# A change to a kernel

A Trainium2 kernel in raw Bass. Each change is traced through the code before it is run; then its result is given, and at the end why.

## The inputs

From the reference program:

~~~python
D_MODEL = 1024
BATCH = 1
SEQ = 256
DEPTH = 2
N_MIXERS = 2
N_A_LAYERS = (DEPTH + 1) // 2
N_B_LAYERS = DEPTH // 2
ATT_HEADS = 16
ATT_KV_HEADS = 4
HEAD_DIM = D_MODEL // ATT_HEADS
GROUP = ATT_HEADS // ATT_KV_HEADS
IDX_HEADS = 8
IDX_DIM = 64
TOPK_MAX = 256
Q_BLOCK = 128
ROPE_THETA = 10000.0
Q_COLS = ATT_HEADS * HEAD_DIM
KV_COLS = ATT_KV_HEADS * HEAD_DIM
IQ_COLS = IDX_HEADS * IDX_DIM
IK_COLS = IDX_DIM
IW_COLS = IDX_HEADS
IN_COLS = Q_COLS + 2 * KV_COLS + IQ_COLS + IK_COLS + IW_COLS
RWKV_HEAD = 64
RWKV_HEADS = D_MODEL // RWKV_HEAD
DECAY_LORA = 64
ICL_LORA = 64
GATE_LORA = 160
LNX_EPS = 64e-5
D_FF = 4 * D_MODEL
NORM_EPS = 1e-6
N_MIXERS_2 = 4
CONV_WIDTH = 3
CONV_DIM = D_MODEL
DIL_WINDOWS = (128, 512, 2048)
DIL_RATES = (1, 4, 16)
DIL_HEADS = 8
DIL_HEAD_DIM = D_MODEL // DIL_HEADS
DIL_DIM = DIL_HEADS * DIL_HEAD_DIM
SWA_HALF = 128
SWA_Q_HEADS = 16
SWA_KV_HEADS = 4
SWA_HEAD_DIM = 64
SWA_DIM = SWA_Q_HEADS * SWA_HEAD_DIM
DIFF_HEADS = 8
def setup_inputs(seed=0):
    out = dict(first_inputs(seed))
    for name, value in second_inputs(seed + 1).items():
        if name != "x":
            out[name + "_2"] = value
    return out
def setup_inputs(seed=0):
    import zlib
    import numpy as np
    out = dict(_drawn_inputs(seed))
    spreads = {}
    factors = {'rwkv_w1': 8.0,
     'rwkv_w2': 8.0,
     'rwkv_a0': 3.184,
     'rwkv_a1': 3.501,
     'rwkv_a2': 3.645,
     'rwkv_k_k': 4.519,
     'rwkv_k_a': 4.311,
     'rwkv_r_k': 3.441,
     'rwkv_lnx_w': 7.426,
     'rwkv_lnx_b': 7.47,
     'norm_g_2': 5.55,
     'final_g_2': 2.829}
    for name, (base, spread) in spreads.items():
        noise = np.random.default_rng([zlib.crc32(name.encode()), seed]).standard_normal(out[name].shape)
        drawn = base * np.exp(spread * noise) if base else spread * noise
        out[name] = __import__('jax').numpy.asarray(drawn.astype(out[name].dtype))
    for name, factor in factors.items():
        out[name] = (out[name] * factor).astype(out[name].dtype)
    return out
~~~

## The kernel

This version passes the check below. Parts that the changes do not touch are left out, as marked.

~~~python
from contextlib import ExitStack
import numpy as np
import concourse.bass as bass
from concourse import mybir
F32 = mybir.dt.float32
F32R = mybir.dt.float32r
BF16 = mybir.dt.bfloat16
ACT = mybir.ActivationFunctionType
ALU = mybir.AluOpType
AX = mybir.AxisListType
P = 128
SEQ = 256
TILES = SEQ // P
D = 1024
KT = D // P
# ... lines 16 to 38 left out
PARAM_COLS = 232
# ... lines 40 to 44 left out
CHUNKS = SEQ // CHUNK
DECAY_SCALE = -float(np.exp(-0.5))
LNX_EPS = 64e-5
LORA, GLORA = 64, 160
GHALF = GLORA // 2
DIL_HEADS, DIL_HD, DIL_GROUPS = 8, 128, 3
DIL_RATES, DIL_HALF = (1, 4, 16), (64, 64, 64)
STREAM = {}
_at = 0
for _name, _blocks in (("dsa", 4), ("dsa_out", 2), ("mlp0", 16), ("rkv", 6), ("rwkv_out", 2), ("mlp1", 16),
                       ("conv", 8), ("conv_out", 2), ("dil", 16), ("dil_out", 2)):
    STREAM[_name] = _at
    _at += _blocks * PER_BLOCK
def rope_rows(dim, rows):
    inv = (1.0 / (np.float32(ROPE_THETA) ** (np.arange(0, dim, 2, dtype=np.float32) / np.float32(dim)))).astype(np.float32)
    ang = np.arange(SEQ, dtype=np.float32)[None, :] * inv[:, None]
    cos, sin = np.cos(ang), np.sin(ang)
    both = np.stack([np.concatenate([cos, cos]), np.concatenate([-sin, sin])], 1)
    return np.tile(both, (rows // dim, 1, 1)).astype(np.float32)
def rope_sines(dim, rows):
    half = rope_rows(dim, dim)[dim // 2:, 1]
    return np.tile(half, (2 * rows // dim, 1))
def dil_order():
    tile, far, near, low = np.meshgrid(np.arange(TILES), np.arange(TILES), np.arange(32), np.arange(2), indexing="ij")
    return (P * far + 4 * near + 2 * tile + low).reshape(-1)
def dil_keys(i):
    own = slice(i * P, (i + 1) * P)
    return (0, slice(0, SEQ), 0), (1, own, SEQ), (2, own, SEQ + P)
def shape_constants():
    p = np.arange(P)
    t = np.arange(SEQ)
    ident = np.eye(P, dtype=np.float32)
    row = p[:, None] % CHUNK
    col = np.arange(CHUNK)[None, :]
    strict, incl = row < col, row <= col
    block16, block32 = (row // 16 == col // 16), (row // 32 == col // 32)
    cross_mask = np.concatenate([strict & block32 & ~block16, strict & ~block32], 1)
    head_ones = np.kron(np.eye(2), np.ones((RN, RN)))
    in_half = np.arange(P) % 64
    head_of = np.zeros((P, 2, 32), np.float32)
    rows_of = np.zeros((P, 2, 2, P), np.float32)
    for par in range(2):
        for h in range(2):
            head_of[h * RN:(h + 1) * RN, par, 2 * par + h] = 1.0
            for s in range(2):
                rows_of[:, s, par, h * RN:(h + 1) * RN] = (in_half == 32 * s + 2 * par + h)[:, None]
    parts = {
        "ident": ident,
        "ones": np.ones((P, P), np.float32),
        "rope64": rope_rows(HD, P),
        "sin64": rope_sines(HD, P),
        "swap": ident[p // HD * HD + (p + HD // 2) % HD],
        "rope128": rope_rows(DIL_HD, P)[:, :, dil_order()],
        "unit": (row == col).astype(np.float32),
        "minus_unit": -(row == col).astype(np.float32),
        "own_mask": -(strict & block16).astype(np.float32),
        "cross_mask": -cross_mask.astype(np.float32),
        "key_mask": -strict.astype(np.float32),
        "read_mask": incl.astype(np.float32),
        "head_ones": head_ones.astype(np.float32),
        "keep": np.tile((t % CHUNK != 0).astype(np.float32), (P, 1)),
        "head_of": head_of,
        "rows_of": rows_of,
    }
    causal = np.where(t[None, None, :] <= (p[:, None, None] + P * np.arange(TILES)[None, :, None]), 0.0, NEG)
    at = dil_order()
    dil = np.zeros((P, TILES, BLOCK))
    for i in range(TILES):
        for g, keys, first in dil_keys(i):
            q, k, r = at[P * i:P * (i + 1), None], at[None, keys], DIL_RATES[g]
            seen = ((q - k) % r == 0) & (np.abs(q - k) <= DIL_HALF[g] * r)
            dil[:, i, first:first + seen.shape[1]] = np.where(seen, 0.0, 1.0)
    parts_bf = {"shut_bf": NEG * ident, "causal": causal, "dil_mask": dil, "unseen": (causal < 0).astype(np.float32)}
    return parts, parts_bf
def program(nc, A, out):
    parts, parts_bf = shape_constants()
    with ExitStack() as keep:
        def sem(name):
            return keep.enter_context(nc.semaphore(name))
        def room(stack):
# ... lines 125 to 137 stand in the diff
                return plan(room(s))
        def scan_temps(t, u):
            return dict(tok=t(f"tok{u}", [P, 8, P]), aw=t(f"aw{u}", [P, 8, 2, CHUNK]), reads=t(f"reads{u}", [P, 8, 2, CHUNK]),
                        cross=t(f"cross{u}", [P, 2, 8, CHUNK]), keys=t(f"keys{u}", [P, 8, CHUNK]),
                        n=t(f"n{u}", [P, 8, CHUNK]), m=t(f"m{u}", [P, 8, CHUNK]), q=t(f"q{u}", [P, 8, CHUNK]))
        def ring_plan(t):
            temps = dict(cross=t("cross0", [P, 2, 8, CHUNK]), n=t("n0", [P, 8, CHUNK]), m=t("m0", [P, 8, CHUNK]),
                         aw=t("aw0", [P, 8, 2, CHUNK]), tok=t("tok0", [P, 8, P]))
            gated = t("glora", [P, PAIRS, SEQ])
            temps.update(q=t("q0", [P, 8, CHUNK]), keys=t("keys0", [P, 8, CHUNK]), reads=t("reads0", [P, 8, 2, CHUNK]))
            return temps, gated
        scan_a, glora = scope(ring_plan)
        w_hi = sb("w_hi", [P, RING, GRAN], F32R)
        w_lo = sb("w_lo", [P, RING, GRAN], F32R)
        X = sb("X", [P, TILES, D])
        n_const = sum(int(np.prod(v.shape[1:])) for v in parts.values())
        n_const_bf = sum(int(np.prod(v.shape[1:])) for v in parts_bf.values()) - TILES * SEQ
        const = sb("const", [P, n_const])
# ... lines 156 to 161 stand in the diff
            n = int(np.prod(v.shape[1:]))
            view[name] = const[:, at:at + n]
            at += n
        at = 0
        for name, v in parts_bf.items():
            n = int(np.prod(v.shape[1:]))
            if at < n_const_bf:
                view[name] = const_bf[:, at:at + n]
            at += n
        sum0, sum1, total, rstd, mid_sum, mid_rest, gained0, gained1, mid_rstd, square_sum, square_rstd = (stat[:, 2 * n:2 * n + 2] for n in range(11))
        warm = [stat[:, 22:23], stat[:, 23:24], stat[:, 24:25]]
        diag = per_head[:, :].rearrange("p (i t) -> p i t", i=TILES)
        swap = view["swap"]
        ident, shut_bf, ones, unit = view["ident"], view["shut_bf"], view["ones"], view["unit"]
        rope64 = view["rope64"].rearrange("p (a t) -> p a t", a=2)
        sin64 = view["sin64"]
        tables64 = const[:, 2 * P:2 * P + 3 * SEQ].rearrange("p (a t) -> p a t", a=3)
        rope128 = view["rope128"].rearrange("p (a t) -> p a t", a=2)
        causal = view["causal"].rearrange("p (i s) -> p i s", i=TILES)
        dil_mask = view["dil_mask"].rearrange("p (i s) -> p i s", i=TILES)
        minus_unit, own_mask, key_mask, read_mask, head_ones = (view[n] for n in ("minus_unit", "own_mask", "key_mask", "read_mask", "head_ones"))
        cross_mask = view["cross_mask"].rearrange("p (m t) -> p m t", m=2)
        head_of = view["head_of"].rearrange("p (a h) -> p a h", a=2)
        rows_of = view["rows_of"].rearrange("p (s a m) -> p s a m", s=2, a=2)
        def xn_plan(t):
            t("xn_under", [P, 3 * KT * SEQ])
            return t("xn", [P, TILES, D])
        xn = scope(xn_plan)
        def mixer_plan(t):
            g2 = t("g2", [GHALF, 2, D])
            t("act_hi0_lo0_under", [P, 2 * KT * SEQ])
            return dict(g2=g2, vT=t("vT", [P, PAIRS, SEQ]), a=t("a", [P, PAIRS, SEQ]))
        mixer = scope(mixer_plan)
        scan = [scan_a, scope(lambda t: scan_temps(t, 1))]
        act_f = sb("act_f", [P, KT, SEQ])
        act_hi, act_lo = [], []
        for u in range(2):
            act_hi.append(sb(f"act_hi{u}", [P, KT, SEQ], F32R))
            act_lo.append(sb(f"act_lo{u}", [P, KT, SEQ], F32R))
        def dsa_plan(t):
            return dict(
                qT=t("qT", [P, HEADS // 2, SEQ]), kT=t("kT", [P, KV_HEADS, SEQ]),
                k_rot=t("k_rot", [P, 2, SEQ]),
                qiT=t("qiT", [P, IDX_HEADS // 2, SEQ]), ki_rot=t("ki_rot", [P, 2, SEQ]),
                v=t("v", [P, TILES, KV_COLS]), wi=t("wi", [P, TILES, IDX_HEADS]),
                xs=t("xs", [P, 2, BLOCK]), rot=t("rot", [P, 2, BLOCK]),
                relu=t("relu", [P, 4, BLOCK]), score=t("score", [P, TILES, SEQ]),
                top8=t("top8", [P, TILES, 8]), bias=t("sel_bias", [P, TILES, SEQ], BF16),
                p=t("probs", [P, 2, GROUP, SEQ]), pT=t("probsT", [P, 2, TILES, BLOCK]),
                mx=t("mx", [P, 2, GROUP]), nb=t("nb", [P, 2, GROUP]), den=t("den", [P, 2, GROUP]),
                rden=t("rden", [P, 2, GROUP]),
                w_idx=t("w_idx", [P, KT, HD + IDX_HEADS]), w_idx_hi=t("w_idx_hi", [P, KT, HD + IDX_HEADS], F32R),
                w_idx_lo=t("w_idx_lo", [P, KT, HD + IDX_HEADS], F32R), wiT=t("wiT", [P, SEQ]),
                unseen=t("unseen", [P, TILES, SEQ], BF16),
            )
        def mlp_plan(t):
            return dict(relu=t("ff_relu", [P, 2, BLOCK]), sq=t("ff_sq", [P, 2, BLOCK]),
                        mod_w=t("mod_w", [P, 3, D]),
                        mod_all=t("mod_all", [P, 3 * D]),
                        hi=t("ff_hi", [P, 2, 4, SEQ], F32R), lo=t("ff_lo", [P, 2, 4, SEQ], F32R))
        def rwkv_plan(t):
            over = dict(rr=t("rr", [P, PAIRS, SEQ]), k=t("k_r", [P, PAIRS, SEQ]), bk=t("bk", [P, PAIRS, CHUNKS, 2, CHUNK]),
                        uv=t("uv", [P, PAIRS, CHUNKS, 2, RN]), gmid=t("gmid", [GHALF, 2, SEQ]), pc=t("pc", [P, PAIRS, CHUNKS]),
                        v_mean=t("v_mean", [P, PAIRS, CHUNKS]))
            flat = over["bk"][:, :, :, :, :].rearrange("p a c s t -> p (a c s t)")
            over["ka"] = flat[:, 2 * D:4 * D].rearrange("p (a t) -> p a t", t=SEQ)
            over["raw_kk"] = flat[:, 0:2 * D].rearrange("p (a t) -> p a t", t=SEQ)
            over["kk_square"] = over["ka"]
            free = over["uv"][:, :, :, :, :].rearrange("p a c s t -> p (a c s t)")
            over["f_w"], over["f_a"] = (free[:, 2 * D * n:2 * D * (n + 1)].rearrange("p (k t) -> p k t", t=SEQ) for n in range(2))
            over["y"], over["g"] = over["bk"][:, :, :, 0, :], over["bk"][:, :, :, 1, :]
            with ExitStack() as s:
                t2 = room(s)
                over.update(hT=t2("hT", [P, KT, SEQ + 1]), xx=t2("xx", [P, KT, SEQ]),
                            w1=t2("w1", [P, KT, LORA]), a1=t2("a1", [P, KT, LORA]),
                            mid=t2("mid", [P, SEQ]), g1=t2("g1", [P, KT, GLORA]))
                t2("w2a2_under", [P, 7 * D - KT * (2 * SEQ + 1 + 2 * LORA + GLORA) - SEQ])
                over["w2a2"] = t2("w2a2", [P, D])
            for n in ("kk", "pinv", "cum", "sg"):
                over[n] = t(n, [P, PAIRS, SEQ])
# ... lines 242 to 255 left out
        S = scope(dsa_plan)
# ... lines 257 to 263 left out
        def column(first, n=KT):
            return pcol[:, first:first + n]
# ... lines 266 to 287 left out
        turned, f_ready = sem("turned"), sem("f_ready")
# ... lines 289 to 322 left out
        PE_STEPS = ("own", "tok", "square", "keys", "reads", "grow1", "fourth", "grow2", "eighth", "grow3", "kept",
                    "half", "grow4", "taken", "whole", "grow5", "solved", "y", "gain", "flow", "carry")
        DVE_STEPS = ("own", "turned", "cross", "grow0", "square_t", "keys", "reads", "grow1", "fourth_t", "grow2", "grow3",
                     "grow3_t", "grow4", "grow4_t", "grow5", "u", "w", "gain", "flow", "carry")
# ... lines 327 to 361 left out
        def _(sp):
# ... lines 363 to 448 left out
        def _(pool):
            def root(n, i):
                pool.wait_ge(sums_full, TILES * n + i + 1)
                pool.tensor_tensor(rstd[:, i:i + 1], total[:, i:i + 1], half_neg[:, i:i + 1], ALU.pow).then_inc(rstd_ready, 1)
# ... lines 453 to 466 left out
            def mid_root():
                pool.wait_ge(mid_total, 2)
                pool.tensor_tensor(mid_rstd, mid_sum, half_neg[:, :], ALU.pow).then_inc(mid_rooted, 1)
# ... lines 470 to 575 left out
            pool.memset(half_neg[:, :], -0.5).then_inc(filled, 1)
# ... lines 577 to 593 left out
        def _(act):
# ... lines 595 to 634 left out
            def init():
                act.dma_start(pcol[:, :], A["params"]).then_inc(params_loaded, 16)
                act.wait_ge(filled, 1)
                act.activation(warm[0], half_neg[:, 0:1], ACT.Silu)
# ... lines 639 to 645 left out
            def dsa():
# ... lines 647 to 678 left out
                act.activation(c_col[:, :], COND, ACT.Silu).then_inc(cond_ready, 1)
# ... lines 680 to 708 left out
                act.activation(warm[0], c_col[:, 0:1], ACT.Exp)
# ... lines 710 to 823 left out
            def rwkv_in():
# ... lines 825 to 863 left out
                def keep_a(half):
# ... lines 865 to 867 left out
                    for pair in range(4 * half, 4 * half + 4):
                        kept = act.activation(R["ka"][:, pair, :], mixer["a"][:, pair, :], ACT.Identity, bias=less_k_a[:, pair:pair + 1], scale=K_A[:, pair:pair + 1])
# ... lines 870 to 982 left out
            def rwkv_out():
# ... lines 984 to 998 left out
                act.activation(warm[1], ones[:, 0:1], ACT.Sqrt)
# ... lines 1000 to 1058 left out
            def dilated():
# ... lines 1060 to 1090 left out
                for n in range(4):
# ... lines 1092 to 1102 left out
                    if n == 1:
                        act.activation(warm[2], c_col[:, 0:1], ACT.Exp)
# ... lines 1105 to 1131 left out
        def _(dve):
# ... lines 1133 to 1222 left out
            def dsa():
# ... lines 1224 to 1249 left out
                dve.tensor_scalar(less_k_a[:, :], K_A, -1.0, 1.0, ALU.mult, ALU.add).then_inc(less_ready, 1)
# ... lines 1251 to 1398 left out
            def weigh_mod(l, n, k):
# ... lines 1400 to 1404 left out
                if isinstance(k, int) and k == 0:
                    dve.tensor_scalar(total, part, c_col[:, 0:1], None, ALU.mult).then_inc(mod_used[n], 1)
                else:
                    dve.wait_ge(mod_used[n], k + KT * l)
                    c = c_col[:, k:k + 1] if isinstance(k, int) else c_col[:, bass.ds(k, 1)]
# ... lines 1410 to 1480 left out
            def modulation(l):
                dve.wait_ge(mod_full, 4 * l + 2)
                dve.tensor_tensor(mod_col[:, l, :], bank[(1, 3)[l]][:, 0:2 * KT], B_MOD[l], ALU.add).then_inc(mod_ready, 1)
            def mod_gain(l):
                dve.wait_ge(mod_ready, 4 * l + 1)
                dve.scalar_tensor_tensor(gain[:, l, :], mod_col[:, l, KT:2 * KT], 1.0, NORM2[l], ALU.add, ALU.mult).then_inc(mod_ready, 1)
# ... lines 1487 to 1619 left out
            def scan_loop():
# ... lines 1621 to 1626 left out
                for it in range(SCAN_TURNS):
# ... lines 1628 to 1696 left out
                    for u in range(2):
# ... lines 1698 to 1700 left out
                        product(u, "gain")
# ... lines 1702 to 1769 left out
            def conv():
                base = STREAM["conv"]
                dve.wait_ge(mod_ready, 4)
                scale_turned(5, 0, act_f, gain[:, 0, :], f_ready, mod_col[:, 0, 0:KT], LATE_TURN)
                scale_turned(5, 1, act_f, gain[:, 0, :], f_ready, mod_col[:, 0, 0:KT], LATE_TURN)
# ... lines 1775 to 1777 left out
                for b in range(2, 4):
                    scale_turned(5, b, act_f, gain[:, 0, :], f_ready, mod_col[:, 0, 0:KT], LATE_TURN)
# ... lines 1780 to 1838 left out
            def dilated():
                base = STREAM["dil"]
                dve.wait_ge(mod_ready, 6)
                scale_and_split(6, 6, gain[:, 1, :], mod_col[:, 1, 0:KT], "dil")
# ... lines 1843 to 1928 left out
        def _(pe):
# ... lines 1930 to 2079 left out
            def wake(n):
                for _ in range(n):
# ... lines 2082 to 2085 left out
            def dsa():
# ... lines 2087 to 2113 left out
                pe.matmul(bank[5][:, 0:SEQ], ones, per_head[:, :], start=True, stop=True).then_inc(side_full, 1)
# ... lines 2115 to 2314 left out
            def fill(n, b):
                for _ in range(n):
                    pe.matmul(bank[b][:, 0:SEQ], ones, const[:, 0:SEQ], start=True, stop=True)
            def mod_columns(l, part):
# ... lines 2319 to 2325 left out
                for k in range(KT * part, KT * (part + 1)):
                    mm = pe.matmul(bank[(1, 3)[l]][:, k:k + 1], M["mod_all"][:, k * P:(k + 1) * P], ones[:, 0:1], start=True, stop=True)
                mm.then_inc(mod_full, 1)
            def mod_gate(n, banks=(5, 3)):
                at = 2 * D + n * BLOCK
                pe.matmul(bank[banks[n]][:, :], ones, M["mod_all"][:, at:at + BLOCK], start=True, stop=True).then_inc(mod_full, 1)
# ... lines 2332 to 2580 left out
                    return mm
                def chunk(t, c):
                    return lambda at, pair: t[at, pair, c * CHUNK:(c + 1) * CHUNK]
                def states(c):
                    return (lambda at, pair: R["g"][at, pair, 0, :]) if c == 1 else lambda at, pair: R["state"][at, c - 2, pair, :]
                for u in range(2):
                    pe.wait_ge(sc_dve[u], at_dve(SCAN_TURNS - 1, "flow"))
                    pe.wait_ge(sc_act[u], at_act(SCAN_TURNS - 1, "y"))
                for c in range(1, CHUNKS):
                    if c > 1:
                        pe.wait_ge(chain_ready, c - 1)
                    if c < CHUNKS - 1:
                        chunk_products(c - 1, chunk(R["kk"], c), states(c)).then_inc(chain_full, 1)
                    if c == 1:
                        for u in range(2):
                            pe.wait_ge(sc_dve[u], at_dve(SCAN_TURNS - 1, "carry"))
                    if c > 2:
                        pe.wait_ge(y_ready, c - 2)
                    chunk_products(2 + c % 2, states(c), chunk(R["rr"], c)).then_inc(y_full, 1)
                    if c == 2:
                        pe.wait_ge(y_sq, 2)
                        head_sums(6, R["sg"], TOKENS[0]).then_inc(var_full, 1)
                pe.wait_ge(rw_inverse, 2)
                spread_tile(0).then_inc(spread_full, 1)
                for c in range(2, CHUNKS):
                    pe.wait_ge(y_sq, c + 1)
                    sums = head_sums(7, R["sg"], slice(c * CHUNK, (c + 1) * CHUNK))
                sums.then_inc(var_full, 1)
                pe.wait_ge(y_ready, CHUNKS - 1)
                fill(5, 0)
                for n in range(2):
                    if n == 0:
                        for j in range(2):
                            gs = tuple(STREAM["rwkv_out"] + 2 * j + k for k in range(2))
                            entering_tokens(gs, act_hi[0], act_lo[0], (2 * j, 2 * j + 1), (bank[0][:, :],), (0,),
                                            (mix_hi, 12 + j + 1), (mix_lo, 12 + j + 1))
                            if j == 0:
                                pe.wait_ge(rw_inverse, 3)
                                spread_tile(1).then_inc(spread_full, 1)
                        for q in range(PER_BLOCK):
                            g = STREAM["rwkv_out"] + q
                            pe.wait_ge(mix_lo, 14 + q // 2 + 1)
                            token_tile(1, g % RING, act_hi[0], act_lo[0], (2 * q, 2 * q + 1), BLOCK, bank[1][:, :], q == 0,
                                       q == PER_BLOCK - 1).then_inc(granule_used, 1)
                        continue
                    for q in range(PER_BLOCK):
                        g = STREAM["rwkv_out"] + PER_BLOCK * n + q
                        token_granule(g, g % RING, act_hi[0], act_lo[0], (2 * q, 2 * q + 1), BLOCK,
                                      (bank[2][:, :], bank[3][:, :]), q == 0, q == PER_BLOCK - 1)
                        if q == 0:
                            mlp_turn(1, 0)
            def conv():
                base = STREAM["conv"]
                hi, lo = act_hi[0], act_lo[0]
                pe.wait_ge(up_relu, 4 * FF_STEPS)
                fill(2, 1)
                mod_columns(1, 0)
                turn_scaled(2, xn, LATE_TURN)
                mod_columns(1, 1)
                for half in range(2):
                    for n, (left, count) in enumerate(((conv_x, 1), (conv_t, 1), (conv_b, 1), (conv_z, 2))):
                        if half:
                            pe.wait_ge(left, count)
                        for q in range(PER_BLOCK):
                            if n == 1 and half == q == 0:
                                pe.wait_ge(mod_ready, 5)
                            g = base + 16 * half + 4 * n + q
                            if n == half == 0:
                                entering_features(g, g % RING, hi, lo, q, (bank[0], bank[1]), (act_hi_ready, 4 * 4 + q + 1), (act_lo_ready, 4 * 4 + q + 1))
                            else:
                                feature_granule(g, g % RING, hi, lo, q, (bank[2 * n], bank[2 * n + 1]))
                pe.wait_ge(conv_x, 2)
                pe.wait_ge(conv_t, 2)
                out_linear("conv_out", 5, 1, by_tile=True)
            def dilated():
                base = STREAM["dil"]
                hi, lo = act_hi[0], act_lo[0]
                pe.wait_ge(mod_used[2], 2 * KT)
                def gates():
                    mod_gate(0)
# ... lines 2661 to 2666 stand in the diff
                    token_halves(0, (base + PER_BLOCK * 12) % RING, hi, lo, 0, bank[0], range(2))
                def pair(it):
                    for n in range(2):
                        pe.wait_ge(rope_x, it * 4 + (7 + 2 * n))
                        if n == 1:
                            pe.wait_ge(mod_ready, 8)
                        for q in range(PER_BLOCK):
                            if isinstance(it, int) and it == n == 0:
                                entering_features(base + q, (base + q) % RING, hi, lo, q, (bank[0], bank[1]), (act_hi_ready, 4 * 6 + q + 1),
                                                  (act_lo_ready, 4 * 6 + q + 1))
                            else:
                                feature_granule(number(base, 4 * n + q, it), (base + 4 * n + q) % RING, hi, lo, q, (bank[2 * n], bank[2 * n + 1]),
                                                held=begin_gates if isinstance(it, int) and it == 5 and n == 1 and q == PER_BLOCK - 1 else None)
                pair(0)
                with pe.Fori(1, 5) as it:
                    pair(it)
                pair(5)
                for n in range(4):
                    if n < 2:
                        pe.wait_ge(rope_x, 31 + 2 * n)
                    else:
                        pe.wait_ge(vz_copied, 2 * (n - 1))
                    if n < 3:
                        for q in range(PER_BLOCK):
                            halves_granule(base + PER_BLOCK * (12 + n) + q, hi, lo, q, [bank[2 * (n % 2) + i] for i in range(TILES)], 2 if n == q == 0 else 0)
                units = DIL_HEADS * TILES
                def logits(u):
                    h, i, scores = u // TILES, u % TILES, bank[u % 4]
                    if u >= 4:
                        pe.wait_ge(p_ready, 8 + u - 3)
                    pe.matmul(scores[:, :], shut_bf, dil_mask[:, i, :], start=True, stop=False, skip_group_check=True)
                    for g, keys, first in dil_keys(i):
                        q, n = g * DIL_HEADS + h, keys.stop - keys.start
                        mm = pe.matmul(scores[:, first:first + n], L["qk"][:, q, i * P:(i + 1) * P],
                                       L["qk"][:, DIL_GROUPS * DIL_HEADS + q, keys], start=False, stop=True, skip_group_check=True)
                    mm.then_inc(s_full, 1)
                def turn_probs(u):
                    pe.wait_ge(probs_sum, 2 * u + 2)
                    if u >= 2:
                        pe.wait_ge(pT_ready_act, KV_HEADS + u - 1)
                    for s in range(TILES):
                        mm = pe.transpose(bank[4 + u % 2][:, s * P:(s + 1) * P], LA["p"][:, u % 2, s * P:(s + 1) * P], ident)
                    mm.then_inc(pT_full, 1)
                def values(u):
                    h, slot = u // TILES, u % 2
                    pe.wait_ge(pT_ready_act, KV_HEADS + u + 1)
                    if u >= 2:
                        pe.wait_ge(o_ready, u - 1)
                    for s in range(TILES):
                        mm = pe.matmul(bank[6 + slot][:, 0:P], LA["pT"][:, slot, s, :], L["v"][:, s, h * P:(h + 1) * P], start=s == 0, stop=s == TILES - 1)
                    mm.then_inc(o_full, 1)
                for q in range(PER_BLOCK):
                    g = base + PER_BLOCK * 15 + q
                    halves_granule(g, hi, lo, q, [bank[2 + i] for i in range(TILES)])
                    if q == 1:
                        pe.wait_ge(vz_copied, 6)
                        pe.wait_ge(rope_done, 30)
                        logits(0)
                        logits(1)
                turn_probs(0)
                pe.wait_ge(vz_copied, 7)
                logits(2)
                turn_probs(1)
                pe.wait_ge(vz_copied, 8)
                logits(3)
                values(0)
                for u in range(2, units):
                    if u + 2 < units:
                        logits(u + 2)
                    values(u - 1)
                    turn_probs(u)
                    if u >= units - 3:
                        turn_heads(u - units + 3)
                values(units - 1)
                out_linear("dil_out", 7, by_tile=True, at=4, behind=lambda: turn_heads(3))
            init()
            dsa()
            mlp(0)
            rwkv_in()
            rwkv_mid()
# ... lines 2747 to 2778 left out
~~~

## The check

Each version is built for the chip and then run in the instruction-level simulator with its race detector on. The run must end, and the outputs must be finite and agree with the reference within bounds. A version can fail by a data race, a semaphore race, a deadlock, NaN or inf, wrong values, a read of memory that it has not written, or a refusal by the build. The simulator fills memory that was never written with NaN and refuses most reads of bytes that still belong to an earlier tile.

## Change 1, to the kernel above

~~~diff
--- before.py
+++ after.py
@@ -125,13 +125,6 @@
             return lambda name, shape, dt=F32: stack.enter_context(nc.sbuf_tensor(name, shape, dt))
         sb = room(keep)
         bank = [keep.enter_context(nc.psum_tensor(f"bank{b}", [P, BLOCK], F32)) for b in range(8)]
-        pcol = sb("pcol", [P, PARAM_COLS])
-        mod_col = sb("mod_col", [P, 2, 2 * KT])
-        gain = sb("gain", [P, 2, KT])
-        c_col = sb("c_col", [P, KT])
-        stat = sb("stat", [P, 26])
-        half_neg = sb("half_neg", [P, 2])
-        less_k_a = sb("less_k_a", [P, KT])
         raw = sb("raw", [P, RING, GRAN])
         def scope(plan):
             with ExitStack() as s:
@@ -156,6 +149,13 @@
         const_bf = sb("const_bf", [P, n_const_bf], BF16)
         gate = sb("gate", [P, 2, D])
         scale_row = sb("scale_row", [P, D])
+        pcol = sb("pcol", [P, PARAM_COLS])
+        mod_col = sb("mod_col", [P, 2, 2 * KT])
+        gain = sb("gain", [P, 2, KT])
+        c_col = sb("c_col", [P, KT])
+        stat = sb("stat", [P, 26])
+        half_neg = sb("half_neg", [P, 2])
+        less_k_a = sb("less_k_a", [P, KT])
         per_head = sb("per_head", [P, SEQ])
         view, at = {}, 0
         for name, v in parts.items():
@@ -2661,6 +2661,8 @@
                     pe.wait_ge(x_updated, 22)
                     mod_gate(1)
                 turn_scaled(3, X, LATE_TURN, gates, ordered=True)
+                for _ in range(4):
+                    pe.matmul(bank[2][:, 0:1], ones, ones[:, 0:1], start=True, stop=True)
                 def begin_gates():
                     pe.wait_ge(rope_x, 31)
                     pe.wait_ge(lo_ready, base + PER_BLOCK * 12 + 1)
~~~

### Trace

1. Hunk one removes `pcol`, `mod_col`, `gain`, `c_col`, `stat`, `half_neg` and `less_k_a` from before `raw`. Hunk two allocates the same seven, with the same names and shapes, between `scale_row` and `per_head`. Hunk three adds, after `turn_scaled(3, X, LATE_TURN, gates, ordered=True)`, four TensorE matmuls into column 0 of `bank[2]`. They have no wait and no increment.

2. Allocation bytes per partition: 928 + 128 + 64 + 32 + 104 + 8 + 32 = 1296 bytes, once before and once after. The total does not grow. `raw` through `scale_row` slide down together, so `scope(ring_plan)` still lies on the same bytes relative to `w_hi` and `w_lo`: its stack closes before `w_hi` is allocated, and all three moved equally.

3. Does anything use a moved name too early? `scan_a, glora = scope(ring_plan)` uses only its `t`. The slices `stat[:, 2 * n:2 * n + 2]`, `warm` and `diag` come after the new position. `n_const` depends on `parts` alone. From `per_head` on, the sum of earlier sizes is the same, so the overlays behind it (`xn_plan`, `mixer_plan`, `dsa_plan`) keep their relations. All seven stay in `keep`, outside every scope, and no overlay covers them. The move closes.

4. Operands of the new matmul: `ones` is [128,128] F32 in SBUF, `ones[:, 0:1]` is [128,1], and the output is [128,1] F32 in one PSUM bank. The form matches `mod_columns`, and `ones` was loaded long before. Legal. Each writes 128.0 into column 0 of bank 2 on all 128 partitions, with `start=True`.

5. Who owns bank 2 at that moment? `LATE_TURN` and the body of `turn_scaled` are left out, so the turn's banks must be bounded from printed users. The data is KT × SEQ = 2048 floats per partition, four banks of 512; `scale_turned(5, b, ...)` runs for b = 0, 1 and 2, 3, which agrees.

6. Excluded banks. In `conv`, `mod_columns(1, 0)` and `mod_columns(1, 1)` write `bank[3]` on either side of the turn, and `modulation` reads 3 afterwards: 3 is out. In `dilated`, `gates` runs `mod_gate(0)` into bank 5 with no printed wait for a turned block, and nothing printed protects that gate from the turn: 5 is very probably out. `entering_features(..., q, (bank[0], bank[1]), (act_hi_ready, 4 * 6 + q + 1), ...)` writes banks 0 and 1 at q = 0, when only block 0 is required to have been split; at most one of those two can hold a turned block.

7. Left are 2, 4, 6, 7 and one of 0 or 1, for four places. Bank 2 is therefore very likely among them. An even set 0, 2, 4, 6 would fit all uses: gates on 5 and 3, modulation columns on 3. The one escape is 4, 6, 7 with 0 or 1.

8. The original protection of bank 2: its first printed write after the turn is in `pair(0)` at n = 1, after all q of n = 0 waited through `act_hi_ready` 28 and `act_lo_ready` 28, and after `rope_x` 9 and `mod_ready` 8. So the passing code lets VectorE finish all four blocks before TensorE writes bank 2 again.

9. The new writes stand before every one of those waits. The last thing ahead of them on TensorE is the final transposes of the turn. VectorE runs `scale_and_split(6, 6, gain[:, 1, :], mod_col[:, 1, 0:KT], "dil")`, which reads a turned block only after those transposes signal. Matmuls complete in program order, but that orders TensorE with itself only. With bank 2 holding a block, trip 1 writes column 0 while VectorE is about to read it or is reading it, and trips 2 to 4 do the same. The Trainium skill's PSUM page says a TensorE write and a VectorE read on one bank and quadrant at once is a collision, and that hardware does not arbitrate.

10. Could an earlier wait order them? `mod_used[2]` at 2·KT concerns `mod_all`, and `x_updated` 22 concerns the conv output. Neither says that block was read. Conv's own output in bank 2 is probably drained by then, so that older reader is not the trouble. The value would also be damaged (128.0 in place of a feature of token 0), but the unordered access is met first.

11. Weighing: the buffer move is sound. The four matmuls likely write a bank whose turned block VectorE has yet to read, with no wait between. No wait can hang, and no semaphore changes. The forecast is a data race on PSUM bank 2; the doubt is the unprinted `LATE_TURN`.

Verdict before the run: it fails with a data race (chance of passing: 14 in 100).

### Result

The version failed with a data race.

~~~text
PsumBankConflict: PSUM bank conflict (core 0): DVE READ(bank2) and the earlier PE WRITE(bank2) both use PSUM bank 2, partitions 0-31, and nothing orders them: the earlier instruction is PE instruction #6939 and engine DVE is only synchronized with PE instructions through #6935.
Prior Instruction I-9666 :  PE Matmult out=[dt.float32@bank2_set:[[512, 128], [1, 1]]] in=[dt.float32@const_set+128:[[3072, 128], [1, 1]], dt.float32@const_set+128:[[3072, 128], [1, 128]]] start_tensor_calc=True stop_tensor_calc=True tile_size=(128, 128) tile_position=(0, 0) 
Current Instruction I-3644 : DVE TensorScalarPtr wait:S[turned]>=24 out=[dt.float32@act_f_set+1536:[[2048, 128], [1, 256]]] in=[dt.float32@bank2_set:[[512, 128], [1, 256]], dt.float32@gain_set+14:[[16, 128], [1, 1]], dt.float32@mod_col_set+22:[[32, 128], [1, 1]]] op0=AluOpType.mult reverse0=False op1=AluOpType.add reverse1=False apply_transpose=False is_tensor_scalar_addr=False is_scalar_tensor_tensor=False is_tensor_tensor_scan=False negate_second_output=False 
~~~

## Trying a fix

Steps 8 and 9 found this fault. PE #6939, the last of the four matmuls, writes `bank[2]`. DVE, after `turned` 24, is synchronized only through #6935 and reads that bank into `act_f` at 1536, so bank 2 holds block 3. The repair must put the writes behind the waits for `act_hi_ready` 28 and `act_lo_ready` 28.

~~~diff
--- before.py
+++ after.py
@@ -2662,6 +2662,4 @@
                     mod_gate(1)
                 turn_scaled(3, X, LATE_TURN, gates, ordered=True)
-                for _ in range(4):
-                    pe.matmul(bank[2][:, 0:1], ones, ones[:, 0:1], start=True, stop=True)
                 def begin_gates():
                     pe.wait_ge(rope_x, 31)
@@ -2673,4 +2671,7 @@
                         if n == 1:
                             pe.wait_ge(mod_ready, 8)
+                            if isinstance(it, int) and it == 0:
+                                for _ in range(4):
+                                    pe.matmul(bank[2][:, 0:1], ones, ones[:, 0:1], start=True, stop=True)
                         for q in range(PER_BLOCK):
                             if isinstance(it, int) and it == n == 0:
~~~

The four matmuls now stand in `pair(0)` at n = 1, directly before the first granule that writes `bank[2]`, behind the same printed waits that made that granule safe. The granule is likely to start its sum afresh and so to overwrite column 0. No wait or count is added, so no deadlock arises. The remaining risk is a wait on bank 2 inside the left-out `feature_granule`, or a fault of the buffer move that the first one hid; both look small. Chance of passing: 93 in 100.

The patched version passed the check.

The run confirms that the writes behind `pair(0)`'s waits are ordered and that no second fault shows under the check; the patched version was not run on a chip. The patch cures the fault, and gives up the filler directly after the turn. "The repair must put the writes behind the waits" is too strong: any wait that covers the reads would do. The bodies of `entering_features` and `scale_and_split` are left out, so which wait ahead of the moved writes covers VectorE's read of bank 2 is inferred from the printed arguments. "The last of the four matmuls" is likely, not printed.

## Why change 1 failed

The rule, from the message and the Trainium skill's PSUM page: a TensorE write and a VectorE read of one bank and quadrant must be ordered. The page gives `PSUM_COLLISION`, status 1004 and wrong read data, so overlap harms a chip. A write of 128.0 could also replace token 0's values (not run). Before the change, the split waits of n = 0 in `pair(0)` stood ahead of the next printed write.

The trace in hindsight. Steps 8 and 9 decided it, and both hold. Recounted: 1296 bytes moved, 4 · 6 + 3 + 1 = 28, `rope_x` 4 · 0 + 9 = 9. Steps 5 to 7 inferred the turn's banks because `LATE_TURN` is left out; the set 0, 2, 4, 6 was a guess. The message settles that bank 2 holds feature tile 6, which rules out the escape of 4, 6, 7 with 0 or 1. The remaining banks of the set stay unproved. The patched version keeps the buffer move, which bears out step 3 under the check.

To carry over. When TensorE writes are added, right after a transpose phase or elsewhere, find which banks another engine is still accessing or has yet to read, and which later wait first shows that it has finished. A write placed before that wait can move behind it, or behind any wait that covers the reads, or go to a bank that no other engine is accessing or has yet to read.
